# A change to a kernel

A Trainium2 kernel in Tile. Each change is traced through the code before it is run; then its result is given, and at the end why.

## The inputs

From the reference program:

~~~python
D_MODEL = 1024
BATCH = 1
SEQ = 256
DEPTH = 1
HEAD_DIM = 64
BLOCK = 128
DIL_PATTERNS = ((128, 1), (512, 4), (2048, 16))
N_DIL_GROUPS = 3
DIL_HEADS_PER_GROUP = 8
DIL_HEADS = N_DIL_GROUPS * DIL_HEADS_PER_GROUP
DIL_WIDTH = DIL_HEADS * HEAD_DIM
DIL_MERGED = DIL_HEADS_PER_GROUP * HEAD_DIM
SWA_WINDOW = 128
SWA_Q_HEADS = 16
SWA_KV_HEADS = 2
SWA_Q_WIDTH = SWA_Q_HEADS * HEAD_DIM
SWA_KV_WIDTH = SWA_KV_HEADS * HEAD_DIM
IN_WIDTHS = (DIL_WIDTH, DIL_WIDTH, DIL_WIDTH, SWA_Q_WIDTH, SWA_KV_WIDTH, SWA_KV_WIDTH, D_MODEL, D_MODEL)
IN_WIDTH = sum(IN_WIDTHS)
MOE_GROUPS = 4
EXPERTS_PER_GROUP = 8
N_EXPERTS = MOE_GROUPS * EXPERTS_PER_GROUP
TOP_K = 2
D_EXPERT = 512
RMS_EPS = 1e-6
kernel_name = 'hybrid_dilated_swa_sink_hiermoe_block'
_drawn_inputs = setup_inputs
def setup_inputs(seed: int = 0) -> dict:
    key = jax.random.key(seed)
    ks = jax.random.split(key, 20)
    f32 = jnp.float32
    def nrm(k, shape, fan_in):
        return jax.random.normal(k, shape, f32) * (fan_in ** -0.5)
    return {
        'x': jax.random.normal(ks[0], (BATCH, SEQ, D_MODEL), f32),
        'g_mix': 1.0 + 0.05 * jax.random.normal(ks[1], (DEPTH, D_MODEL), f32),
        'w_in': nrm(ks[2], (DEPTH, D_MODEL, IN_WIDTH), D_MODEL),
        'sinks': jax.random.normal(ks[3], (DEPTH, SWA_Q_HEADS), f32),
        'w_br_dil': nrm(ks[4], (DEPTH, DIL_MERGED, D_MODEL), DIL_MERGED),
        'w_br_swa': nrm(ks[5], (DEPTH, SWA_Q_WIDTH, D_MODEL), SWA_Q_WIDTH),
        'w_out': nrm(ks[6], (DEPTH, D_MODEL, D_MODEL), D_MODEL),
        'g_ffn': 1.0 + 0.05 * jax.random.normal(ks[7], (DEPTH, D_MODEL), f32),
        'w_group': nrm(ks[8], (DEPTH, D_MODEL, MOE_GROUPS), D_MODEL),
        'b_group': 0.01 * jax.random.normal(ks[9], (DEPTH, MOE_GROUPS), f32),
        'w_router': nrm(ks[10], (DEPTH, D_MODEL, N_EXPERTS), D_MODEL),
        'b_router': 0.01 * jax.random.normal(ks[11], (DEPTH, N_EXPERTS), f32),
        'w_e_gate': nrm(ks[12], (DEPTH, N_EXPERTS, D_MODEL, D_EXPERT), D_MODEL),
        'w_e_up': nrm(ks[13], (DEPTH, N_EXPERTS, D_MODEL, D_EXPERT), D_MODEL),
        'w_e_down': nrm(ks[14], (DEPTH, N_EXPERTS, D_EXPERT, D_MODEL), D_EXPERT),
        'g_final': 1.0 + 0.05 * jax.random.normal(ks[15], (D_MODEL,), f32),
    }
def setup_inputs(seed=0):
    import zlib
    import numpy as np
    out = dict(_drawn_inputs(seed))
    spreads = {}
    factors = {'b_group': 6.28, 'b_router': 3.94}
    for name, (base, spread) in spreads.items():
        noise = np.random.default_rng([zlib.crc32(name.encode()), seed]).standard_normal(out[name].shape)
        drawn = base * np.exp(spread * noise) if base else spread * noise
        out[name] = __import__('jax').numpy.asarray(drawn.astype(out[name].dtype))
    for name, factor in factors.items():
        out[name] = (out[name] * factor).astype(out[name].dtype)
    return out
~~~

## The kernel

This version passes the check below. Parts that the changes do not touch are left out, as marked.

~~~python
from contextlib import ExitStack
import numpy as np
import concourse.bass as bass
import concourse.tile as tile
from concourse import mybir
from concourse._compat import with_exitstack
F32 = mybir.dt.float32
F32R = mybir.dt.float32r
I32 = mybir.dt.int32
U32 = mybir.dt.uint32
AF = mybir.ActivationFunctionType
ALU = mybir.AluOpType
AX = mybir.AxisListType
P = 128
T = 256
D = 1024
NT = T // P
NK = D // P
EPS = 1e-6
# ... lines 20 to 30 stand in the diff
    d0 = p - c[:, :P]
    d1 = p + P - c
    def dist(delta, unit, back, ratio):
        ok = (delta >= 0) & (delta % unit == 0) & (delta <= back * unit)
        return np.where(ok, delta * ratio, BIG)
    ratio = [2.0 ** (-8.0 * g / 3.0) for g in range(3)]
    cols = [dist(d0, u, b, r) for u, b, r in zip(DIL_UNITS, DIL_BACK, ratio)]
    cols += [dist(d1, u, b, r) for u, b, r in zip(DIL_UNITS, DIL_BACK, ratio)]
    cols += [dist(d0, 1, 127, 1.0), dist(d1, 1, 127, 1.0)]
    big = np.concatenate(cols, axis=1)
# ... lines 41 to 47 stand in the diff
    qd = np.stack([-0.125 / _sig_dil(2 * a + half) for a in range(4)], axis=1)
    qs = np.stack([-0.125 / _sig_swa(2 * a + half) for a in range(8)], axis=1)
    small = np.concatenate([ident, tri, ones, count, eidx, gwt, qd, qs], axis=1)
    return small.astype(np.float32), big.astype(np.float32)
# ... lines 52 to 55 left out
C_ID, C_TRI, C_ONE, C_CNT, C_EIX, C_GWT, C_QD, C_QS = 0, 128, 256, 384, 512, 544, 548, 552
C_SMALL = 560
B_DIL0, B_DIL1, B_SWA0, B_SWA1 = 0, 384, 1152, 1280
C_BIG = 1536
@with_exitstack
def tile_hybrid_block(
    ctx: ExitStack,
    tc: tile.TileContext,
    x, g_mix, w_in, sinks, w_br_dil, w_br_swa, w_out, g_ffn, w_group, b_group,
    w_router, b_router, w_e_gate, w_e_up, w_e_down, g_final, c_small, c_big, out,
):
    nc = tc.nc
    x, w_in, out = x[0], w_in[0], out[0]
    w_br_dil, w_br_swa, w_out = w_br_dil[0], w_br_swa[0], w_out[0]
    w_group, w_router = w_group[0], w_router[0]
# ... lines 71 to 77 stand in the diff
        return ps.tile(shape, F32, tag=tag, name=name)
    def mm(o, lhsT, rhs, start, stop):
# ... lines 80 to 88 stand in the diff
    warm = sb.tile([P, 2], F32, tag="warm", name="warm")
    nc.gpsimd.memset(warm[:, 0:1], 1.0)
    nc.gpsimd.memset(warm[:, 1:2], EPS)
    eps = warm[:, 1:2]
    wout = sb.tile([P, 1], F32, tag="wout", name="wout")
# ... lines 94 to 100 stand in the diff
            src, k0, nk, c0, ncol = self.items[self.n]
            s = self.free.pop(0)
# ... lines 103 to 109 stand in the diff
            self.tiles[self.n] = (t, s)
            self.n += 1
    units = []
    items = []
    def unit(src, nk, c0, ncol, kind, arg=None):
        first = len(items)
        for k0 in range(0, nk, 4):
            items.append((src, k0, min(4, nk - k0), c0, ncol))
        units.append(dict(first=first, nk=nk, ncol=ncol, kind=kind, arg=arg))
    for g in range(3):
        unit(w_in, 8, O_QD + 512 * g, 512, "qd", g)
        unit(w_in, 8, O_KD + 512 * g, 512, "kd", g)
        unit(w_in, 8, O_VD + 512 * g, 512, "vd", g)
    unit(w_in, 8, O_KS, 256, "kvs")
    for j in range(2):
        unit(w_in, 8, O_QS + 512 * j, 512, "qs", j)
    for j in range(2):
        unit(w_in, 8, O_GD + 512 * j, 512, "gd", j)
    for j in range(2):
        unit(w_in, 8, O_GS + 512 * j, 512, "gs", j)
    for j in range(2):
        unit(w_br_dil, 4, 512 * j, 512, "brd", j)
    for j in range(2):
        unit(w_br_swa, 8, 512 * j, 512, "brs", j)
    for j in range(2):
# ... lines 135 to 158 stand in the diff
        u, kp = conv_next
        if u >= len(units):
            return
        un = units[u]
        n, half = un["first"] + kp // 2, kp % 2
        while stream.n <= n:
            stream.load()
# ... lines 166 to 172 stand in the diff
        V.tensor_tensor(out=w[:, 1, :, :ncol], in0=r, in1=w[:, 0, :, :ncol].bitcast(F32), op=ALU.subtract)
        wtiles[(u, kp)] = w
        last = kp == un["nk"] // 2 - 1
        if half == 1 or last:
            stream.free.append(s)
            stream.load()
        conv_next[:] = [u + 1, 0] if last else [u, kp + 1]
    convert.count = 0
    small = {}
    def sm(name, shape, dt=F32):
        return sb.tile(shape, dt, tag=name, name=name)
    gps = bank("T", [P, 512], "gps")
    PE.transpose(gps[:, 0:8], grow, ident[0:8, 0:8])
    for r in range(2):
        PE.transpose(gps[:, 8 + 4 * r:12 + 4 * r], frow[:, r::2], ident[0:4, 0:4])
# ... lines 188 to 192 left out
        A.activation(dst, ssq, AF.Sqrt, scale=1.0 / D, bias=eps)
# ... lines 194 to 200 left out
    V.tensor_tensor_reduce(out=ht[:, 1, :], in0=xt[:, 1, :], in1=xt[:, 1, :], scale=1.0, scalar=0.0,
                           op0=ALU.mult, op1=ALU.add, accum_out=ssq[:, 1:2])
    for t in range(NT):
        rstd_of(rs0[:, t:t + 1], ssq[:, t:t + 1])
    V.tensor_scalar(ht[:, 0, :], xt[:, 0, :], rs0[:, 0:1], None, op0=ALU.mult)
    A.activation(ht[:, 1, :], xt[:, 1, :], AF.Copy, scale=rs0[:, 1:2])
    for kq in range(4):
        pt = bank(("T", "V")[kq % 2], [P, 2, T], f"hps{kq}")
        for t in range(NT):
            for kk in range(2):
                k = 2 * kq + kk
                PE.transpose(pt[:, kk, t * P:(t + 1) * P], ht[:, t, k * P:(k + 1) * P], ident)
        for kk in range(2):
            k = 2 * kq + kk
            A.activation(hT_hi[:, k, :], pt[:, kk, :], AF.Copy, scale=gcol[:, k:k + 1])
# ... lines 216 to 231 stand in the diff
        bankn[0] ^= 1
        return bank(f"A{bankn[0]}", [P, 512], f"acc{acc.n}")
    acc.n = 0
    def three(o, a_hi, a_lo, b_hi, b_lo, start, stop):
        mm(o, a_hi, b_hi, start, False)
        mm(o, a_lo, b_hi, False, False)
        mm(o, a_hi, b_lo, False, stop)
    flip = [0]
    def copy_any(dst, src):
        flip[0] ^= 1
        if flip[0]:
            V.tensor_copy(dst, src)
        else:
            A.copy(dst, src)
    def evac(un, half, o):
        kind, arg = un["kind"], un["arg"]
# ... lines 248 to 262 stand in the diff
                V.tensor_copy(vs[t], tp[:, t * P:(t + 1) * P])
        elif kind in ("qs", "qd"):
            for cc in range(2):
                c = 2 * half + cc
                if kind == "qs":
                    dst, col = qs[:, 4 * arg + c, :], cs[:, C_QS + 4 * arg + c:C_QS + 4 * arg + c + 1]
                else:
                    dst, col = qk[arg][:, 0, c, :], cs[:, C_QD + c:C_QD + c + 1]
                V.tensor_scalar(dst, ov[:, cc, :], col, None, op0=ALU.mult)
        elif kind == "kd":
            A.copy(qk[arg][:, 1, 2 * half:2 * half + 2, :], ov)
        elif kind == "vd":
# ... lines 275 to 287 stand in the diff
            x2 = late["x2"]
            V.tensor_tensor(
                out=x2[:, half, 2 * arg:2 * arg + 2, :, :].rearrange("p k r c -> p k c r"),
                in0=o.rearrange("p (k c r) -> p k c r", k=2, r=2),
                in1=late["x"][:, half, 512 * arg:512 * arg + 512].rearrange("p (k c r) -> p k c r", k=2, r=2),
                op=ALU.add)
    def unit_steps(u):
        un = units[u]
        nkp = un["nk"] // 2
        kind = un["kind"]
        npass = 1 if kind == "kvs" else 2
        for half in range(npass):
            acc.n += 1
            o = acc()
            for kp in range(nkp):
# ... lines 303 to 336 left out
    def softmax(pt_, parts, sinkcols=None):
# ... lines 338 to 343 left out
        for i, (s, dist, scale, init) in enumerate(parts):
# ... lines 345 to 347 left out
            V.tensor_tensor_reduce(out=v, in0=s, in1=dist, scale=float(scale), scalar=init,
                                   op0=ALU.add, op1=ALU.min, accum_out=nm[:, i:i + 1])
            A.activation(v, v, AF.Exp, bias=nm[:, i:i + 1], scale=-1.0, accum_out=den[:, i:i + 1])
            views.append(v)
        if sinkcols is not None:
            es = sb.tile([P, 4], F32, tag="es", name=f"es{softmax.n}")
            V.tensor_tensor(out=es.rearrange("p (h q) -> p h q", h=2),
                            in0=nm.rearrange("p (h q) -> p h q", h=2),
                            in1=sinkcols.unsqueeze(2).to_broadcast([P, 2, 2]), op=ALU.add)
            A.activation(es, es, AF.Exp)
            V.tensor_tensor(out=den, in0=den, in1=es, op=ALU.add)
        V.reciprocal(den[:, 0:n], den[:, 0:n])
        for i, v in enumerate(views):
            V.tensor_scalar(v, v, den[:, i:i + 1], None, op0=ALU.mult)
    softmax.n = 0
    nsink = sm("nsink", [P, 16])
    V.tensor_scalar(nsink, sink, -1.0, None, op0=ALU.mult)
    def swa_pair(a):
        kv = a // 4
        sc = bank(f"S{a % 2}", [P, 2, 512], f"ssc{a}")
        for b in range(2):
            r = slice(64 * b, 64 * b + 64)
            mm(sc[:, b, 0:P], qs[r, a, 0:P], kx[kv][r, 0:P], True, True)
            mm(sc[:, b, P:P + T], qs[r, a, P:T], kx[kv][r, :], True, True)
        pp = sb.tile([P, 1152], F32, tag=f"P{a % 2}", name=f"sp{a}")
        parts = []
        for b in range(2):
            h = 2 * a + b
            parts.append((sc[:, b, 0:P], cb[:, B_SWA0:B_SWA0 + P], _sig_swa(h), nsink[:, h:h + 1]))
            parts.append((sc[:, b, P:P + T], cb[:, B_SWA1:B_SWA1 + T], _sig_swa(h), nsink[:, h:h + 1]))
        softmax(pp, parts, sink[:, 2 * a:2 * a + 2])
        yield
        pT = sb.tile([P, 1152], F32, tag=f"PT{a % 2}", name=f"spT{a}")
        for b in range(2):
            tp = bank("T", [P, 512], f"stp{a}_{b}")
# ... lines 383 to 389 stand in the diff
            mm(o[r, 0:T], vs[0][:, 64 * kv:64 * kv + 64], pT[:, 384 * b:384 * b + T], True, False)
        for b in range(2):
            r = slice(64 * b, 64 * b + 64)
            mm(o[r, P:T], vs[1][:, 64 * kv:64 * kv + 64], pT[:, 384 * b + T:384 * b + 384], False, True)
        ys_hi, ys_lo = late["ys_hi"], late["ys_lo"]
        A.copy(ys_hi[:, a, :], o[:, 0:T])
        V.tensor_tensor(out=ys_lo[:, a, :], in0=o[:, 0:T], in1=ys_hi[:, a, :].bitcast(F32), op=ALU.subtract)
        yield
    def dil_slot(i):
        a, b = i // 2, i % 2
        r = slice(64 * b, 64 * b + 64)
        s0 = bank("S0", [P, 2, 512], f"ds0_{i}").rearrange("p b c -> p (b c)")
        s1 = bank("S1", [P, 2, 512], f"ds1_{i}").rearrange("p b c -> p (b c)")
        for g in range(3):
            mm(s0[:, g * P:(g + 1) * P], qk[g][r, 0, a, 0:P], qk[g][r, 1, a, 0:P], True, True)
        for g in range(3):
            mm(s1[:, g * T:(g + 1) * T], qk[g][r, 0, a, P:T], qk[g][r, 1, a, :], True, True)
        pp = sb.tile([P, 1152], F32, tag=f"P{i % 2}", name=f"dp{i}")
        softmax(pp, [(s0[:, 0:384], cb[:, B_DIL0:B_DIL0 + 384], _sig_dil(i), BIG),
                     (s1[:, 0:768], cb[:, B_DIL1:B_DIL1 + 768], _sig_dil(i), BIG)])
        yield
        pT = sb.tile([P, 1152], F32, tag=f"PT{i % 2}", name=f"dpT{i}")
        for g in range(3):
            tp = bank("T", [P, 512], f"dtp{i}_{g}")
            PE.transpose(tp[:, 0:P], pp[:, g * P:(g + 1) * P], ident)
# ... lines 415 to 421 stand in the diff
        for g in range(3):
            hc = slice((g * 8 + i) * 64, (g * 8 + i) * 64 + 64)
            mm(o[r, 0:T], vd[0][:, hc], pT[:, 384 * g:384 * g + T], g == 0, False)
            mm(o[r, P:T], vd[1][:, hc], pT[:, 384 * g + T:384 * g + 384], False, g == 2)
        if b == 1:
# ... lines 427 to 440 stand in the diff
        live = True
        for _ in main:
            credit += ratio
            while live and credit >= 1.0:
                credit -= 1.0
                live = next(side, "end") != "end"
        while live:
            live = next(side, "end") != "end"
    def steps_of(kinds):
        for u, un in enumerate(units):
            if un["kind"] in kinds:
                yield from unit_steps(u)
    chunk_items = []
    for e in range(NE):
        for k2 in range(4):
# ... lines 456 to 466 stand in the diff
                    t[:, j * 1024:(j + 1) * 1024],
                    src[e, 256 * i:256 * (i + 1), :].rearrange("(p r) c -> p (r c)", r=2))
        else:
            eng.dma_start(
                t.rearrange("p (c o) -> p c o", c=2),
                w_e_down[e, 256 * i:256 * (i + 1), :].rearrange("(c p) o -> p c o", p=P))
    def next_slot(name):
        nchunk[0] += 1
        return slot(ring[(nchunk[0] - 1) % len(ring)], [P, 2048], name)
    def prefetch(n):
        for _ in range(n):
            m = nchunk[0]
            if m >= len(chunk_items):
                return
            e, what, i = chunk_items[m]
            t = next_slot(f"ew{m}")
            fill(t, e, what, i)
            chunks[(e, what, i)] = t
    rs2 = sm("rs2", [P, 2])
    ss2 = sm("ss2", [P, 2, 2])
    gate = sm("gate", [P, NT, NE])
    asg = sm("asg", [P, NT, NE])
    pos = sm("pos", [P, NT, NE])
    rt = {}
    def route_half(t, hh):
        x2 = late["x2"]
        if hh == 0:
            rt["x2T", t] = sb.tile([P, 1152], F32, tag=f"PT{t}", name=f"x2T{t}")
            rt["junk", t] = sb.tile([P, 1152], F32, tag=f"P{t}", name=f"junk{t}")
        x2T, junk = rt["x2T", t], rt["junk", t]
        A.activation(junk[:, 0:512], x2[:, t, 2 * hh:2 * hh + 2].rearrange("p k r c -> p (k r c)"), AF.Square,
                     accum_out=ss2[:, t, hh:hh + 1])
        tp = bank(("T", "V")[hh], [P, 512], f"xtp{t}_{hh}")
        for j in range(4):
            kr = 4 * hh + j
            PE.transpose(tp[:, j * P:(j + 1) * P], x2[:, t, kr // 2, kr % 2, :], ident)
        V.tensor_copy(x2T[:, hh * 512:hh * 512 + 256], tp[:, 0:256])
        A.copy(x2T[:, hh * 512 + 256:hh * 512 + 512], tp[:, 256:512])
    def route_rstd(t):
        V.tensor_tensor(out=ss2[:, t, 0:1], in0=ss2[:, t, 0:1], in1=ss2[:, t, 1:2], op=ALU.add)
        rstd_of(rs2[:, t:t + 1], ss2[:, t, 0:1])
    def route_logits(t, hh):
        if hh == 0:
            rt["lp", t] = bank(f"S{t}", [P, 2, 512], f"lp{t}")[:, 0, :]
        lp, x2T = rt["lp", t], rt["x2T", t]
        for kr in range(4 * hh, 4 * hh + 4):
            mm(lp[:, 0:NG + NE], x2T[:, kr * P:(kr + 1) * P], wr[:, kr // 2, kr % 2, :], kr == 0, kr == 7)
    def route_pick(t):
        lg = sm(f"lg{t}", [P, NG + NE])
        V.scalar_tensor_tensor(out=lg, in0=rt["lp", t][:, 0:NG + NE], scalar=rs2[:, t:t + 1], in1=rb,
                               op0=ALU.mult, op1=ALU.add)
        gm = sm(f"gm{t}", [P, 8])
        oh = sm(f"oh{t}", [P, 8])
        V.tensor_reduce(gm[:, 0:1], lg[:, 0:NG], axis=AX.X, op=ALU.max)
        V.scalar_tensor_tensor(out=oh[:, 0:4], in0=lg[:, 0:NG], scalar=gm[:, 0:1], in1=cs[:, C_GWT:C_GWT + 4],
                               op0=ALU.is_ge, op1=ALU.mult)
        V.tensor_reduce(gm[:, 1:2], oh[:, 0:4], axis=AX.X, op=ALU.max)
        V.tensor_scalar(oh[:, 4:8], oh[:, 0:4], gm[:, 1:2], -BIG, op0=ALU.not_equal, op1=ALU.mult)
        me = sm(f"me{t}", [P, NE])
        V.tensor_tensor(out=me.rearrange("p (g e) -> p g e", g=NG),
                        in0=lg[:, NG:].rearrange("p (g e) -> p g e", g=NG),
                        in1=oh[:, 4:8].unsqueeze(2).to_broadcast([P, NG, 8]), op=ALU.add)
# ... lines 529 to 537 left out
        V.scalar_tensor_tensor(out=asg[:, t, :], in0=eix, scalar=f8[:, 1:2], in1=a1, op0=ALU.is_equal, op1=ALU.add)
# ... lines 539 to 544 left out
        V.scalar_tensor_tensor(out=pos[:, t, :], in0=pp_[:, 0:NE], scalar=1.0, in1=asg[:, t, :], op0=ALU.add, op1=ALU.mult)
        rt["pick", t] = (lg, gm, oh, t8, a1)
    def route_gates(t):
        lg, gm, oh, t8, a1 = rt["pick", t]
        wv = sm(f"wv{t}", [P, 8])
        V.tensor_scalar(gm[:, 2:3], gm[:, 0:1], -1.0, None, op0=ALU.mult)
        A.activation(oh[:, 0:4], lg[:, 0:NG], AF.Exp, bias=gm[:, 2:3], accum_out=wv[:, 0:1])
        V.tensor_tensor(out=wv[:, 1:2], in0=t8[:, 1:2], in1=t8[:, 0:1], op=ALU.subtract)
        A.activation(wv[:, 2:3], wv[:, 1:2], AF.Exp)
        V.scalar_tensor_tensor(out=wv[:, 3:4], in0=wv[:, 2:3], scalar=1.0, in1=wv[:, 0:1], op0=ALU.add, op1=ALU.mult)
        V.reciprocal(wv[:, 4:5], wv[:, 3:4])
        V.tensor_tensor(out=wv[:, 5:6], in0=wv[:, 4:5], in1=wv[:, 2:3], op=ALU.mult)
        a2 = sm(f"a2{t}", [P, NE])
        V.tensor_tensor(out=a2, in0=asg[:, t, :], in1=a1, op=ALU.subtract)
        V.tensor_scalar(a1, a1, wv[:, 4:5], None, op0=ALU.mult)
# ... lines 560 to 585 stand in the diff
        if i == 9:
            route_half(0, 0)
        elif i == 10:
# ... lines 589 to 602 left out
    prefetch(11)
    overi = sm("overi", [1, 1], I32)
    gov = sm("gov", [P, NT, NE])
    def count():
        cp = bank("V", [P, 512], "cnt")
        for t in range(NT):
            mm(cp[:, 0:NE], cs[:, C_ONE:C_ONE + P], asg[:, t, :], t == 0, t == NT - 1)
        cmax = sm("cmax", [P, 1])
        over = sm("over", [P, 1])
        V.tensor_reduce(cmax, cp[:, 0:NE], axis=AX.X, op=ALU.max)
        V.tensor_scalar(over, cmax, float(CAP), None, op0=ALU.is_gt)
        V.tensor_copy(overi, over[0:1, :])
        V.scalar_tensor_tensor(out=gov, in0=pos, scalar=float(CAP), in1=gate, op0=ALU.is_gt, op1=ALU.mult)
    ws = [sb.tile([P, 1152], F32, tag=f"P{i}", name=f"ws{i}") for i in range(2)]
    yacc = [bank(f"S{t}", [P, 2, 512], f"yacc{t}") for t in range(NT)]
# ... lines 618 to 636 stand in the diff
                in0=g.rearrange("p (j c) -> p j c", j=4),
                in1=fcol.rearrange("p k r -> p (k r)")[:, 4 * hh:4 * hh + 4].unsqueeze(2).to_broadcast([P, 4, P]),
                op=ALU.mult)
            yield
    def scatter_matrix(e):
        dd = ws[e % 2][:, 256:512].rearrange("p (t s) -> p t s", t=NT)
        for t in range(NT):
            V.tensor_scalar(dd[:, t, :], cs[:, C_CNT:C_CNT + P], pos[:, t, e:e + 1], None, op0=ALU.is_equal)
        cp_ = bank("T", [P, 512], f"ct{e}")
        for t in range(NT):
            PE.transpose(cp_[:, t * P:(t + 1) * P], dd[:, t, :], ident)
        for t in range(NT):
            mm(cp_[:, T:T + 1], dd[:, t, :], gate[:, t, e:e + 1], t == 0, t == NT - 1)
        ct = sb.tile([P, T], F32R, tag=f"ct{e % 2}", name=f"cts{e}")
        gsl = sb.tile([P, 1], F32, tag=f"gsl{e % 2}", name=f"gsl{e}")
        V.tensor_copy(ct, cp_[:, 0:T])
        V.tensor_copy(gsl, cp_[:, T:T + 1])
# ... lines 654 to 700 stand in the diff
        rv = nc.values_load(overi[0:1, 0:1], min_val=0, max_val=1)
        keys = sorted(k for k in chunks)[-6:]
        tl = [chunks[k] for k in keys]
        with tc.If(rv > 0):
            h2T, wg, wd0, wd1, misc = tl[0], tl[1], tl[2], tl[3], tl[4]
            dg = misc[:, 0:256]
            aT = misc[:, 256:1280].rearrange("p (j t) -> p j t", j=4)
            ysc = misc[:, 1280:1792]
            gc = misc[:, 1792:1794]
            sgl = misc[:, 1794:2048]
            for t in range(NT):
                V.tensor_scalar(dg[:, t * P:(t + 1) * P], ident, rs2[:, t:t + 1], None, op0=ALU.mult)
            for kr in range(8):
                o = bank("T", [P, 512], f"ov{kr}")
                for t in range(NT):
                    mm(o[:, t * P:(t + 1) * P], x2[:, t, kr // 2, kr % 2, :], dg[:, t * P:(t + 1) * P], True, True)
                V.tensor_scalar(h2T[:, kr * T:(kr + 1) * T], o[:, 0:T], fcol[:, kr // 2, kr % 2:kr % 2 + 1], None,
                                op0=ALU.mult)
            wgv = wg.rearrange("p (u k r c) -> p u k r c", u=2, k=4, r=2)
            with tc.For_i(0, NE, 1) as e:
# ... lines 721 to 733 stand in the diff
                    o = bank("T", [P, 512], f"og{j}")
                    for u in range(2):
                        for kr in range(8):
                            mm(o[:, u * T:(u + 1) * T], wgv[:, u, kr // 2, kr % 2, :], h2T[:, kr * T:(kr + 1) * T],
                               kr == 0, kr == 7)
                    A.activation(aT[:, j, :], o[:, 0:T], AF.Silu)
                    V.tensor_tensor(out=aT[:, j, :], in0=aT[:, j, :], in1=o[:, T:2 * T], op=ALU.mult)
                for t in range(NT):
                    for g in range(2):
                        o = bank("V", [P, 512], f"od{t}{g}")
                        for c in range(4):
                            wd = (wd0, wd1)[c // 2].rearrange("p (c o) -> p c o", c=2)
                            mm(o, aT[:, c, t * P:(t + 1) * P], wd[:, c % 2, 512 * g:512 * g + 512], c == 0, c == 3)
                        V.tensor_scalar(ysc, o, gc[:, t:t + 1], None, op0=ALU.mult)
                        mm(yacc[t][:, g, :], ident, ysc, False, False)
            for k, t in zip(keys, tl):
                fill(t, *k)
    def run(g, n=1):
        for _ in range(n):
            next(g, None)
    GENERAL_AT = 16
    for _ in gather(0):
        pass
    for t in range(NT):
        route_gates(t)
    count()
    fin = gat = iter(())
# ... lines 761 to 768 stand in the diff
        if e == 0:
            for t in range(NT):
                for g in range(2):
                    mm(yacc[t][:, g, :], ident, x2[:, t, 2 * g:2 * g + 2, :, :].rearrange("p k r c -> p k c r"),
                       True, False)
        run(gu, 3)
        prefetch(4)
        fin = finish(e)
        cts[e] = scatter_matrix(e)
        run(fin)
        run(gat)
        run(fin)
        prefetch(2)
# ... lines 782 to 788 stand in the diff
    for t in range(NT):
        y = yacc[t].rearrange("p g c -> p (g c)")
        A.activation(zq[:, t * D:(t + 1) * D], y, AF.Square, accum_out=ss2[:, t, 0:1])
        rstd_of(rs2[:, t:t + 1], ss2[:, t, 0:1])
        for g in range(2):
# ... lines 794 to 800 stand in the diff
    import concourse.bacc as bacc
    from concourse.bass_utils import run_bass_kernel_spmd
    nc = bacc.Bacc("TRN2", target_bir_lowering=False, num_devices=1)
    arrays, args = {}, []
    def given(name, a):
        a = np.ascontiguousarray(a)
        arrays[name] = a
        args.append(nc.dram_tensor(name, a.shape, mybir.dt.from_np(a.dtype), kind="ExternalInput").ap())
# ... lines 809 to 813 left out
    args.append(nc.dram_tensor("out_0_dram", inputs["x"].shape, F32, kind="ExternalOutput").ap())
# ... lines 815 to 818 left out
~~~

## The check

Each version is built for the chip and then run in the instruction-level simulator with its race detector on. The run must end, and the outputs must be finite and agree with the reference within bounds. A version can fail by a data race, a semaphore race, a deadlock, NaN or inf, wrong values, a read of memory that it has not written, or a refusal by the build. The simulator fills memory that was never written with NaN and refuses most reads of bytes that still belong to an earlier tile. Tile gives a tile its slot at its first write; tiles of one tag take their slots in the order in which the code first writes them, while other ready work may be reordered; a deadlock over slots is found when the kernel is built.

## Change 1, to the kernel above

~~~diff
--- before.py
+++ after.py
@@ -20,11 +20,13 @@
 NE = 32
 NG = 4
 HID = 512
-CAP = 64
+CAP = 32
+REP = P // CAP
 DIL_UNITS = (1, 4, 16)
 DIL_BACK = (128, 128, 128)
 O_QD, O_KD, O_VD, O_QS, O_KS, O_VS, O_GD, O_GS = 0, 1536, 3072, 4608, 5632, 5760, 5888, 6912
 BIG = 1e30
+NSLOT = 22
 def _constants():
     p = np.arange(P)[:, None]
     c = np.arange(2 * P)[None, :]
@@ -41,7 +43,7 @@
     ident = np.eye(P)
     tri = (p < np.arange(P)[None, :]).astype(np.float64)
     ones = np.ones((P, P))
-    count = np.tile(np.arange(1, CAP + 1)[None, :], (P, 2))
+    count = np.tile(np.arange(1, CAP + 1)[None, :], (P, REP))
     eidx = np.tile(np.arange(NE)[None, :], (P, 1))
     gwt = np.tile(np.array([8.0, 4.0, 2.0, 1.0])[None, :], (P, 1))
     half = np.arange(P) // 64
@@ -71,7 +73,7 @@
     w_e_gate, w_e_up, w_e_down = w_e_gate[0], w_e_up[0], w_e_down[0]
     sb = ctx.enter_context(tc.tile_pool(name="sb", bufs=1))
     ps = ctx.enter_context(tc.tile_pool(name="ps", bufs=1, space=bass.MemoryType.PSUM))
-    V, A, PE = nc.vector, nc.scalar, nc.tensor
+    V, A, PE, SP = nc.vector, nc.scalar, nc.tensor, nc.sync
     def slot(i, shape, name, dt=F32):
         return sb.tile(shape, dt, tag=f"s{i}", name=name)
     def bank(tag, shape, name):
@@ -80,9 +82,9 @@
         PE.matmul(o, lhsT, rhs, start=start, stop=stop, skip_group_check=True)
     xt = slot(0, [P, NT, D], "xt")
     for t in range(NT):
-        nc.sync.dma_start(xt[:, t, :], x[t * P:(t + 1) * P, :])
+        SP.dma_start(xt[:, t, :], x[t * P:(t + 1) * P, :])
     cs = sb.tile([P, C_SMALL], F32, tag="cs", name="cs")
-    nc.sync.dma_start(cs, c_small)
+    SP.dma_start(cs, c_small)
     ident = cs[:, C_ID:C_ID + P]
     grow = sb.tile([8, P], F32, tag="ct1", name="grow")
     frow = sb.tile([4, 2 * P], F32, tag="ct0", name="frow")
@@ -94,7 +96,7 @@
     A.activation(wout, warm[:, 0:1], AF.Sqrt)
     class Stream:
         def __init__(self, items):
-            self.items, self.tiles, self.n, self.free = items, {}, 0, [18, 19, 20, 21]
+            self.items, self.tiles, self.n, self.free = items, {}, 0, [16, 17, 18, 19]
         def load(self):
             if self.n >= len(self.items):
                 return
@@ -103,7 +105,7 @@
             t = slot(s, [P, 4, 512], f"w{self.n}")
             step = 2 if self.n == 0 else nk
             for j in range(0, nk, step):
-                nc.sync.dma_start(
+                SP.dma_start(
                     t[:, j:j + step, :ncol],
                     src[(k0 + j) * P:(k0 + j + step) * P, c0:c0 + ncol].rearrange("(k p) c -> p k c", p=P),
                 )
@@ -135,24 +137,24 @@
         unit(w_out, 8, 512 * j, 512, "out", j)
     stream = Stream(items)
     stream.load()
-    nc.sync.dma_start(grow, g_mix[0].rearrange("(k p) -> k p", p=P))
-    nc.sync.dma_start(frow, g_ffn[0].rearrange("(k c) -> k c", c=2 * P))
+    SP.dma_start(grow, g_mix[0].rearrange("(k p) -> k p", p=P))
+    SP.dma_start(frow, g_ffn[0].rearrange("(k c) -> k c", c=2 * P))
     for _ in range(3):
         stream.load()
-    cb = slot(13, [P, C_BIG], "cb")
-    nc.sync.dma_start(cb, c_big)
+    cb = slot(9, [P, C_BIG], "cb")
+    SP.dma_start(cb, c_big)
     sink = sb.tile([P, 16], F32, tag="sink", name="sink")
-    nc.sync.dma_start(sink, sinks[0:1, :].to_broadcast([P, 16]))
+    SP.dma_start(sink, sinks[0:1, :].to_broadcast([P, 16]))
     wr = sb.tile([P, 4, 2, NG + NE], F32, tag="wr", name="wr")
     with nc.allow_non_contiguous_dma(reason="router weights: rows of 16 and 128 bytes, once"):
         for k2 in range(4):
-            nc.sync.dma_start(
+            SP.dma_start(
                 wr[:, k2, :, 0:NG], w_group[k2 * 256:(k2 + 1) * 256, :].rearrange("(p r) c -> p r c", r=2))
-            nc.sync.dma_start(
+            SP.dma_start(
                 wr[:, k2, :, NG:], w_router[k2 * 256:(k2 + 1) * 256, :].rearrange("(p r) c -> p r c", r=2))
     rb = sb.tile([P, NG + NE], F32, tag="rb", name="rb")
-    nc.sync.dma_start(rb[:, 0:NG], b_group[0:1, :].to_broadcast([P, NG]))
-    nc.sync.dma_start(rb[:, NG:], b_router[0:1, :].to_broadcast([P, NE]))
+    SP.dma_start(rb[:, 0:NG], b_group[0:1, :].to_broadcast([P, NG]))
+    SP.dma_start(rb[:, NG:], b_router[0:1, :].to_broadcast([P, NE]))
     conv_next = [0, 0]
     wtiles = {}
     def convert():
@@ -166,7 +168,7 @@
         raw, s = stream.tiles[n]
         nk = 2
         ncol = un["ncol"]
-        w = slot(14 + convert.count % 4, [P, 2, 2, 512], f"wh{u}_{kp}", F32R)
+        w = slot(12 + convert.count % 4, [P, 2, 2, 512], f"wh{u}_{kp}", F32R)
         convert.count += 1
         r = raw[:, 2 * half:2 * half + nk, :ncol]
         A.copy(w[:, 0, :, :ncol], r)
@@ -216,16 +218,14 @@
             V.scalar_tensor_tensor(
                 out=hT_lo[:, k, :], in0=pt[:, kk, :], scalar=gcol[:, k:k + 1],
                 in1=hT_hi[:, k, :].bitcast(F32), op0=ALU.mult, op1=ALU.subtract)
-    gd = slot(4, [P, 8, T], "gd")
-    gs = slot(5, [P, 8, T], "gs")
-    qk = [slot(6 + g, [P, 2, 4, T], f"qk{g}") for g in range(3)]
-    vd = [slot(9 + t, [P, 1536], f"v{t}") for t in range(NT)]
+    qk = [slot(4 + g, [P, 2, 4, T], f"qk{g}") for g in range(3)]
+    vd = [slot(7 + t, [P, 1536], f"v{t}") for t in range(NT)]
     kxt = sb.tile([P, 2, T], F32, tag="yh", name="kx")
     vst = sb.tile([P, 2, P], F32, tag="yl", name="vs")
     kx = [kxt[:, j, :] for j in range(2)]
     vs = [vst[:, t, :] for t in range(NT)]
-    qs = slot(11, [P, 8, T], "qs")
-    yd = slot(12, [P, 2, 4, T], "yd", F32R)
+    qs = slot(10, [P, 8, T], "qs")
+    yd = slot(11, [P, 2, 4, T], "yd", F32R)
     late = {}
     bankn = [0]
     def acc():
@@ -248,15 +248,15 @@
         ov = o.rearrange("p (c t) -> p c t", c=2)
         if kind in ("gd", "gs"):
             c = 4 * arg + 2 * half
-            copy_any((gd if kind == "gd" else gs)[:, c:c + 2, :], ov)
+            copy_any(late[kind][:, c:c + 2, :], ov)
         elif kind == "kvs":
             vT = sb.tile([P, T], F32, tag="ct0", name="vT")
             A.copy(kx[0][0:64, :], ov[0:64, 0, :])
             A.copy(kx[1][64:128, :], ov[64:128, 0, :])
             V.tensor_copy(vT, ov[:, 1, :])
-            nc.sync.dma_start(kx[0][64:128, :], kx[0][0:64, :])
-            nc.sync.dma_start(kx[1][0:64, :], kx[1][64:128, :])
-            tp = bank("V", [P, 512], "vsT")
+            SP.dma_start(kx[0][64:128, :], kx[0][0:64, :])
+            SP.dma_start(kx[1][0:64, :], kx[1][64:128, :])
+            tp = bank("T", [P, 512], "vsT")
             for t in range(NT):
                 PE.transpose(tp[:, t * P:(t + 1) * P], vT[:, t * P:(t + 1) * P], ident)
             for t in range(NT):
@@ -275,13 +275,14 @@
             A.copy(vd[half][:, 512 * arg:512 * arg + 512], o)
         elif kind == "brd":
             c = 4 * arg + 2 * half
-            V.tensor_tensor(out=gd[:, c:c + 2, :], in0=gd[:, c:c + 2, :], in1=ov, op=ALU.mult)
+            g = late["gd"][:, c:c + 2, :]
+            V.tensor_tensor(out=g, in0=g, in1=ov, op=ALU.mult)
         elif kind == "brs":
             c = 4 * arg + 2 * half
             m_hi, m_lo = late["m_hi"], late["m_lo"]
-            g = gs[:, c:c + 2, :]
+            g = late["gs"][:, c:c + 2, :]
             V.tensor_tensor(out=g, in0=g, in1=ov, op=ALU.mult)
-            V.tensor_tensor(out=g, in0=g, in1=gd[:, c:c + 2, :], op=ALU.add)
+            V.tensor_tensor(out=g, in0=g, in1=late["gd"][:, c:c + 2, :], op=ALU.add)
             A.copy(m_hi[:, c:c + 2, :], g)
             V.tensor_tensor(out=m_lo[:, c:c + 2, :], in0=g, in1=m_hi[:, c:c + 2, :].bitcast(F32), op=ALU.subtract)
         elif kind == "out":
@@ -383,7 +384,7 @@
             for j in range(3):
                 PE.transpose(tp[:, j * P:(j + 1) * P], pp[:, 384 * b + j * P:384 * b + (j + 1) * P], ident)
             copy_any(pT[:, 384 * b:384 * b + 384], tp[:, 0:384])
-        yield
+            yield
         o = bank("V", [P, 512], f"spv{a}")
         for b in range(2):
             r = slice(64 * b, 64 * b + 64)
@@ -415,7 +416,7 @@
             for j in range(2):
                 PE.transpose(tp[:, (j + 1) * P:(j + 2) * P], pp[:, 384 + g * T + j * P:384 + g * T + (j + 1) * P], ident)
             copy_any(pT[:, 384 * g:384 * g + 384], tp[:, 0:384])
-        yield
+            yield
         if b == 0:
             late["dpv"] = bank("V", [P, 512], f"dpv{a}")
         o = late["dpv"]
@@ -427,14 +428,23 @@
             A.copy(yd[:, 0, a, :], o[:, 0:T])
             V.tensor_tensor(out=yd[:, 1, a, :], in0=o[:, 0:T], in1=yd[:, 0, a, :].bitcast(F32), op=ALU.subtract)
         yield
-    def pipelined(gens):
+    def pipelined(gens, parts):
         gens = list(gens)
         n = len(gens)
         for i in range(n + 2):
-            for lag in range(3):
-                j = i - lag
-                if 0 <= j < n:
-                    next(gens[j])
+            if i < n:
+                next(gens[i])
+                yield
+            mid = gens[i - 1] if 0 < i <= n else None
+            if mid:
+                next(mid)
+                yield
+            if i >= 2:
+                for _ in gens[i - 2]:
+                    yield
+            if mid:
+                for _ in range(parts - 1):
+                    next(mid)
                     yield
     def interleave(main, side, ratio):
         credit = 0.0
@@ -456,11 +466,11 @@
             chunk_items.append((e, 0, k2))
         for h in range(2):
             chunk_items.append((e, 1, h))
-    ring = [1, 8, 9, 11, 13, 12, 6, 7, 4, 5, 20, 21, 18, 19, 14, 15, 16, 17, 2, 3, 10]
+    ring = [1] + list(range(20, NSLOT)) + [7, 8, 10, 9, 4, 5, 6, 18, 19, 16, 17, 12, 13, 14, 15, 2, 3, 11]
     chunks = {}
     nchunk = [0]
     def fill(t, e, what, i, eng=None):
-        eng = eng or nc.sync
+        eng = eng or SP
         if what == 0:
             for j, src in enumerate((w_e_gate, w_e_up)):
                 eng.dma_start(
@@ -560,26 +570,28 @@
         V.scalar_tensor_tensor(out=gate[:, t, :], in0=a2, scalar=wv[:, 5:6], in1=a1, op0=ALU.mult, op1=ALU.add)
     for _ in range(4):
         convert()
+    prefetch(NSLOT - 19)
     for _ in steps_of(("qd", "kd", "vd")):
         pass
-    prefetch(1)
-    interleave(steps_of(("kvs", "qs", "gd")), pipelined(dil_slot(i) for i in range(8)), 24.0 / 34.0)
+    late["gd"] = slot(0, [P, 8, T], "gd")
+    interleave(steps_of(("kvs", "qs", "gd")), pipelined((dil_slot(i) for i in range(8)), 3), 40.0 / 34.0)
     prefetch(2)
-    late["x"] = slot(10, [P, NT, D], "x_again")
-    nc.sync.dma_start(late["x"], x.rearrange("(t p) d -> p t d", p=P))
-    A.activation(gd, gd, AF.Sigmoid)
-    late["ys_hi"] = slot(6, [P, 8, T], "ys_hi", F32R)
-    late["ys_lo"] = slot(7, [P, 8, T], "ys_lo", F32R)
+    A.activation(late["gd"], late["gd"], AF.Sigmoid)
+    late["ys_hi"] = slot(4, [P, 8, T], "ys_hi", F32R)
+    late["ys_lo"] = slot(5, [P, 8, T], "ys_lo", F32R)
+    late["gs"] = slot(6, [P, 8, T], "gs")
     V.tensor_tensor(out=wr, in0=wr, in1=fcol.unsqueeze(3).to_broadcast([P, 4, 2, NG + NE]), op=ALU.mult)
-    interleave(steps_of(("gs", "brd")), pipelined(swa_pair(a) for a in range(8)), 24.0 / 23.0)
-    prefetch(3)
-    A.activation(gs, gs, AF.Sigmoid)
+    interleave(steps_of(("gs", "brd")), pipelined((swa_pair(a) for a in range(8)), 2), 32.0 / 23.0)
+    prefetch(2)
+    A.activation(late["gs"], late["gs"], AF.Sigmoid)
     A.activation(wout, warm[:, 0:1], AF.Sqrt)
+    late["x"] = slot(11, [P, NT, D], "x_again")
+    SP.dma_start(late["x"], x.rearrange("(t p) d -> p t d", p=P))
     late["m_hi"] = slot(2, [P, 8, T], "m_hi", F32R)
     late["m_lo"] = slot(3, [P, 8, T], "m_lo", F32R)
     for _ in steps_of(("brs",)):
         pass
-    prefetch(4)
+    prefetch(3)
     late["x2"] = x2 = slot(0, [P, NT, 4, 2, P], "x2")
     outs = steps_of(("out",))
     for i, _ in enumerate(outs):
@@ -618,19 +630,22 @@
     xeT = {}
     started = [False]
     def gather(e0):
-        dp = ws[(e0 // 2) % 2][:, 0:256]
-        xe = sb.tile([P, 1152], F32, tag=f"PT{(e0 // 2) % 2}", name=f"xe{e0}")
+        q = e0 // REP % 2
+        dp = ws[q][:, 0:256].rearrange("p (t s) -> p t s", t=NT)
+        xe = sb.tile([P, 1152], F32, tag=f"PT{q}", name=f"xe{e0}")
         for t in range(NT):
-            for ee in range(2):
-                V.tensor_scalar(dp[:, t * 128 + ee * 64:t * 128 + ee * 64 + 64], cs[:, C_CNT:C_CNT + 64],
-                                pos[:, t, e0 + ee:e0 + ee + 1], rs2[:, t:t + 1], op0=ALU.is_equal, op1=ALU.mult)
-        xeT[e0 // 2] = xe
+            V.tensor_tensor(
+                out=dp[:, t, :].rearrange("p (e s) -> p e s", e=REP),
+                in0=cs[:, C_CNT:C_CNT + P].rearrange("p (e s) -> p e s", e=REP),
+                in1=pos[:, t, e0:e0 + REP].unsqueeze(2).to_broadcast([P, REP, CAP]), op=ALU.is_equal)
+            V.tensor_scalar(dp[:, t, :], dp[:, t, :], rs2[:, t:t + 1], None, op0=ALU.mult)
+        xeT[e0 // REP] = xe
         for hh in range(2):
             g = bank("TV"[hh] if e0 == 0 else "T", [P, 512], f"ga{e0}_{hh}")
             for t in range(NT):
                 for j in range(4):
                     kr = 4 * hh + j
-                    mm(g[:, j * P:(j + 1) * P], x2[:, t, kr // 2, kr % 2, :], dp[:, t * 128:t * 128 + 128],
+                    mm(g[:, j * P:(j + 1) * P], x2[:, t, kr // 2, kr % 2, :], dp[:, t, :],
                        t == 0 and j == 0, t == NT - 1)
             V.tensor_tensor(
                 out=xe[:, hh * 512:(hh + 1) * 512].rearrange("p (j c) -> p j c", j=4),
@@ -654,47 +669,48 @@
         return ct, gsl
     def gateup(e):
         gu = bank(f"A{e % 2}", [P, 512], f"gu{e}")
-        xe = xeT[e // 2]
+        xe = xeT[e // REP]
+        s0 = (e % REP) * CAP
         for k2 in range(4):
             w = chunks[(e, 0, k2)].rearrange("p (u r c) -> p u r c", u=2, r=2)
             for r in range(2):
                 kr = 2 * k2 + r
-                for j in range(2):
-                    mm(gu[64 * j:64 * j + 64, :], xe[:, kr * P + (e % 2) * 64:kr * P + (e % 2) * 64 + 64],
-                       w[:, :, r, 256 * j:256 * j + 256], kr == 0, kr == 7)
+                for j in range(REP):
+                    mm(gu[CAP * j:CAP * j + CAP, 0:256], xe[:, kr * P + s0:kr * P + s0 + CAP],
+                       w[:, :, r, P * j:P * j + P], kr == 0, kr == 7)
             if k2 == 3:
-                ac = ws[e % 2][:, 512:768]
-                A.activation(ac, gu[:, 0:256], AF.Silu)
-                V.tensor_tensor(out=ac, in0=ac, in1=gu[:, 256:512], op=ALU.mult)
+                ac = ws[e % 2][:, 512:640]
+                A.activation(ac, gu[:, 0:P], AF.Silu)
+                V.tensor_tensor(out=ac, in0=ac, in1=gu[:, P:2 * P], op=ALU.mult)
                 acts[e] = ac
             yield
     acts = {}
     def finish(e):
         ac = acts.pop(e)
         tp = bank("T", [P, 512], f"atp{e}")
-        for b in range(2):
-            PE.transpose(tp[:, b * P:(b + 1) * P], ac[:, b * P:(b + 1) * P], ident)
-        aT = ws[e % 2][:, 768:1024]
-        V.tensor_copy(aT, tp[:, 0:256])
+        PE.transpose(tp[:, 0:P], ac, ident)
+        aT = ws[e % 2][:, 640:768]
+        V.tensor_copy(aT, tp[:, 0:P])
         yield
         dn = bank("V", [P, 512], f"dn{e}")
         for c in range(4):
-            j, b = c // 2, c % 2
             w = chunks[(e, 1, c // 2)].rearrange("p (c o) -> p c o", c=2)
-            for g in range(2):
-                mm(dn[64 * g:64 * g + 64, :], aT[:, b * P + 64 * j:b * P + 64 * j + 64],
-                   w[:, c % 2, 512 * g:512 * g + 512], c == 0, c == 3)
+            for g in range(REP):
+                mm(dn[CAP * g:CAP * g + CAP, 0:256], aT[:, CAP * c:CAP * c + CAP],
+                   w[:, c % 2, 256 * g:256 * g + 256], c == 0, c == 3)
         ct, gsl = cts.pop(e)
-        y_hi = sb.tile([P, 512], F32R, tag="yh", name=f"y_hi{e}")
-        y_lo = sb.tile([P, 512], F32R, tag="yl", name=f"y_lo{e}")
-        A.activation(y_hi, dn, AF.Copy, scale=gsl)
-        V.scalar_tensor_tensor(out=y_lo, in0=dn, scalar=gsl, in1=y_hi.bitcast(F32), op0=ALU.mult, op1=ALU.subtract)
+        y_hi = sb.tile([P, 256], F32R, tag="yh", name=f"y_hi{e}")
+        y_lo = sb.tile([P, 256], F32R, tag="yl", name=f"y_lo{e}")
+        A.activation(y_hi, dn[:, 0:256], AF.Copy, scale=gsl)
+        V.scalar_tensor_tensor(out=y_lo, in0=dn[:, 0:256], scalar=gsl, in1=y_hi.bitcast(F32),
+                               op0=ALU.mult, op1=ALU.subtract)
         yield
         for t in range(NT):
-            for g in range(2):
-                r = slice(64 * g, 64 * g + 64)
-                for i, yy in enumerate((y_hi, y_lo)):
-                    mm(yacc[t][:, g, :], ct[r, t * P:(t + 1) * P], yy[r, :], False, e == NE - 1 and i == 1)
+            for i, yy in enumerate((y_hi, y_lo)):
+                for g in range(REP):
+                    r = slice(CAP * g, CAP * g + CAP)
+                    mm(yacc[t][:, g // 2, (g % 2) * 256:(g % 2) * 256 + 256], ct[r, t * P:(t + 1) * P], yy[r, :],
+                       False, e == NE - 1 and i == 1)
         yield
     cts = {}
     def general():
@@ -721,13 +737,13 @@
                 for t in range(NT):
                     V.tensor_copy(gc[:, t:t + 1], gov[:, t, bass.ds(e, 1)])
                 for i, wd in enumerate((wd0, wd1)):
-                    nc.sync.dma_start(
+                    SP.dma_start(
                         wd.rearrange("p (c o) -> p c o", c=2),
                         w_e_down[bass.ds(e, 1), 256 * i:256 * (i + 1), :].rearrange("a (c p) o -> p (a c) o", p=P))
                 for j in range(4):
                     for u, src in enumerate((w_e_gate, w_e_up)):
                         for k2 in range(4):
-                            nc.sync.dma_start(
+                            SP.dma_start(
                                 wgv[:, u, k2],
                                 src[bass.ds(e, 1), 256 * k2:256 * (k2 + 1), j * P:(j + 1) * P].rearrange(
                                     "a (p r) c -> p (a r) c", r=2))
@@ -761,8 +777,8 @@
     for e in range(NE):
         if e == GENERAL_AT:
             general()
-        if e % 2 == 0 and e + 2 < NE:
-            gat = gather(e + 2)
+        if e % REP == 0 and e + REP < NE:
+            gat = gather(e + REP)
         gu = gateup(e)
         run(gu)
         run(fin)
@@ -782,7 +798,7 @@
         if e == NE - 1:
             A.activation(wout, warm[:, 0:1], AF.Sqrt)
             gf = next_slot("gf")
-            nc.sync.dma_start(gf[:, 0:D], g_final.rearrange("(a d) -> a d", a=1).to_broadcast([P, D]))
+            SP.dma_start(gf[:, 0:D], g_final.rearrange("(a d) -> a d", a=1).to_broadcast([P, D]))
     run(fin)
     zq = next_slot("zq")
     zo = next_slot("zo")
@@ -794,7 +810,7 @@
             c = slice(t * D + g * 512, t * D + g * 512 + 512)
             V.scalar_tensor_tensor(out=zo[:, c], in0=yacc[t][:, g, :], scalar=rs2[:, t:t + 1],
                                    in1=gf[:, g * 512:g * 512 + 512], op0=ALU.mult, op1=ALU.mult)
-            nc.sync.dma_start(out[t * P:(t + 1) * P, g * 512:(g + 1) * 512], zo[:, c])
+            SP.dma_start(out[t * P:(t + 1) * P, g * 512:(g + 1) * 512], zo[:, c])
 _INS = ["x", "g_mix", "w_in", "sinks", "w_br_dil", "w_br_swa", "w_out", "g_ffn", "w_group", "b_group",
         "w_router", "b_router", "w_e_gate", "w_e_up", "w_e_down", "g_final"]
 def kernel(**inputs):
~~~

### Trace

1. The hunks in order.
- `CAP` 64 to 32, `REP = 4`, `NSLOT = 22`; `count` tiled 4 times, still 128 columns at `C_CNT`.
- `SP` aliases `nc.sync` throughout.
- Stream slots 18..21 become 16..19; `cb` goes to s9; conversion slots become 12..15.
- `qk` s4..6, `vd` s7..8, `qs` s10, `yd` s11; `gd`, `gs` become `late` tiles in s0, s6.
- `vsT` moves from bank V to bank T.
- The `yield` in `swa_pair` and `dil_slot` moves inside the transpose loop; `pipelined` takes `parts`.
- New `ring`; prefetch counts 3, 2, 2, 3 (then the unchanged 11); `ys_hi`, `ys_lo` s4, s5; `x_again` s11.
- `gather`: four experts per call.
- `gateup`, `finish`: four column tiles of 32 partitions; `ac`, `aT` 128 wide; `y_hi`, `y_lo` 256 wide.
- The scatter into `yacc[t]`: four row tiles, loops swapped.
- Main loop steps by `REP`.

2. Generators. `dil_slot` yields 1 + 3 + 1 times. `pipelined` gives gen j one `next` at i=j, then 1 + (parts-1) = 3 at i=j+1, then drains it at i=j+2. `swa_pair` has 1 + 2 + 1 with parts 2. For n=8, i=8 has mid = gens[7], i=9 drains gens[7]. Totals are 40 and 32, matching the ratios. Is `P{i%2}` overwritten early? Gen i's softmax comes after gen i-2's transposes, all issued at i-1. Gen i-1 writes `PT{(i-1)%2}` while gen i-2 reads the other parity, and gen i-3 was drained at i-1. Each T tile has its copy before the `yield`. No tag cycle forms.

3. Timing of `kvs`. The old ratio was 24/34, the new 40/34; does attention run before its inputs? `dil_slot` reads `qk`, `vd`, written before the interleave. `swa_pair` reads `qs`, `kx`, `vs`, finished in the first interleave. `dpv` lives across two slots in bank V; `vsT` now sits in T, with transposes and copies inside one `evac`, so it cannot split that group.

4. Slots against the ring `[1,20,21,7,8,10,9,4,5,6,18,19,16,17,12,13,14,15,2,3,11]`, 21 entries.
- `prefetch(3)`: s1, s20, s21. s20 and s21 have no other tenant. s1's earlier tenant (`ht` by elimination) is allocated in lines left out; its printed reads are the early transposes. The fill on SP waits for them; they need x, `cs`, `grow` and `frow`, issued earlier on SP.
- `gd` in s0: `xt` was last read for `ht`. `x2` takes s0 after `brs`, the last reader of `gd`.
- `prefetch(2)`: s7, s8, after `vd`'s last reads.
- s4, s5, s6 take `ys_hi`, `ys_lo`, `gs` after the last `qk` read.
- Second `prefetch(2)`: s10 (`qs`), s9 (`cb`), after the swa loop.
- `x_again` in s11 follows `brd`. `brd` reads `yd`, complete since the first interleave. Its SP DMA waits on `brd` matmuls whose weights were issued earlier.
- `prefetch(3)`: s4, s5, s6 after `brs`.
- `prefetch(11)`: the last 11 entries, after `out`. 3+2+2+3+11 = 21, a full ring.
No new slot number exceeds 21, so SBUF does not grow.

5. Ring in the expert loop. Each expert prefetches 4 + 2 chunks. At e=0, chunks 21..24 reuse slots of chunks 0..3, read by `gateup(0)` just before; 25, 26 reuse chunks 4, 5, read by the second `run(fin)`. The same offset holds for every e, since 6e+21 minus 21 is 6e.

6. `gather`. `gather(e+4)` at e=0 writes `PT1` while experts 0..3 read `PT0`; at e=4 it writes `PT0`, last read by `gateup(3)`. It needs two `run(gat)`, and four trips are available. `dp[:, t, :]` column e·32+s is 1 where `pos == s+1`, then scaled by `rs2`. The tensor_tensor has two SBUF inputs, both from partition 0. `dp` is columns 0:256 of `ws[q]`, apart from 256:512, 512:640, 640:768. At e=28, e+4=32 stops it.

7. `gateup`. j=0..3 writes partitions 32j..32j+31, columns 0:256 = (gate 128, up 128) of hidden block j. Starts 0, 32, 64, 96 are the positions the Trainium skill, TensorE: Matmul & The Clock Gate, lists for tiles. Each `kr == 0` start clears only its own quadrant, so the four groups are independent. That page notes a hardware bug for quadrant 3 only in its xbus table and reports 4×4 packing measured; the build is not shown to refuse it. `ac[32j+s, c]` transposes to `aT[c, 32j+s]`; `aT[:, 32c:32c+32]` pairs with down rows 128c+p in `w[:, c % 2]` of chunk c//2. `dn` partitions 32g+s hold output columns 256g..256g+255. `scatter_matrix` compares all 128 `C_CNT` columns, so `ct` and `gsl` repeat four times along partitions. The arithmetic agrees.

8. The scatter. `mm(yacc[t][:, g // 2, (g % 2) * 256:...], ct[r, ...], yy[r, :], False, ...)` with `r = slice(32g, 32g+32)`. `yacc[t]` is `[P, 2, 512]` fp32: index 0 is one 2 KiB bank, index 1 the next. At e=0, t=0, i=0:
- g=0: rows 0..31, bank 0, bytes 0..1023.
- g=1: rows 32..63, bank 0, bytes 1024..2047.
- g=2: rows 64..95, bank 1, bytes 0..1023.
- g=3: rows 96..127, bank 1, bytes 1024..2047.
Each output spans all 128 partitions. Before the change g=0 (rows 0..63) wrote bank 0 and g=1 (rows 64..127) bank 1, one row tile per bank. Now g=0 and g=1 are different row tiles writing the same bank and quadrants, back to back on PE.

9. Does anything order them? Their column ranges are disjoint, so no data dependency links them; both read `ct` and `y_hi`, ready before g=0. Tile gives two TensorE instructions queue order only, and both halves belong to one tile. The Trainium skill, PSUM — Partial Sum Buffer, states that different row tiles may not access one bank at the same time, that software must synchronise them, and that such writes to one bank and quadrant raise the collision error. Matmuls of distinct row groups run concurrently, so in-order start does not separate them. No line closes this: a bank conflict at the first `finish(0)` scatter, and at every expert after.

10. Remaining places. The swa and dil score matmuls keep their row tile per bank. In `dil_slot`, slots 2a and 2a+1 use rows 0..63 and 64..127 on tag S0, as separate tiles ordered by release. `CAP = 32` makes `general()` more likely to run: the mean load is 16 tokens per expert, and `gov` takes `pos > 32`, which `dd` never matches. Its body changes only by the alias. Seeds at `e == 0` set the written bits of both banks before any scatter.

11. Weighing. Slots, generators and indices close. A build refusal of the tile at partition 96, or of the shared bank, is possible but unsupported by the printed lines. The shared-bank writes from row tiles 0 and 32 in step 8 occur on every schedule. The forecast is a PSUM bank conflict reported as a race.

Verdict before the run: it fails with a data race (chance of passing: 14 in 100).

### Result

The version failed with a data race.

~~~text
PsumBankConflict: PSUM bank conflict (core 0): PE WRITE(yacc0_3202) and the earlier PE WRITE(yacc0_3202) both use PSUM bank 4, partitions 0-31, and nothing orders them: the earlier instruction is PE instruction #2172 and engine PE is only synchronized with PE instructions through #2164. PSUM collision: two Tensor Engine matmuls from different row tiles (stationary operands at SBUF partitions 0 and 32, tiling mode 32x128) write the same PSUM bank quadrant (partitions 0-127 and 0-127) without ordering. The PE array runs different row tiles of one tiling mode concurrently; on trn2 this is NRT error 1004 (PSUM_COLLISION) at 4 or more fp32 columns per matmul and silently wrong sums at 1-2 columns.
Prior Instruction I-3376 :  PE Matmult wait:S[Activation_49]>=227 out=[dt.float32@yacc0_3202_set:[[1024, 128], [1, 256]]] in=[dt.float32r@y_hi0_3357_set:[[256, 32], [1, 256]], dt.float32r@cts0_3318_set:[[256, 32], [1, 128]]] start_tensor_calc=False stop_tensor_calc=False tile_size=(32, 128) tile_position=(0, 0) 
Current Instruction I-3377 :  PE Matmult out=[dt.float32@yacc0_3202_set+256:[[1024, 128], [1, 256]]] in=[dt.float32r@y_hi0_3357_set+8192:[[256, 32], [1, 256]], dt.float32r@cts0_3318_set+8192:[[256, 32], [1, 128]]] start_tensor_calc=False stop_tensor_calc=False tile_size=(32, 128) tile_position=(32, 0) 
~~~

## Trying a fix

Step 8 of the trace found this, and step 9 that nothing orders it: I-3376 is `g=0`, position (0, 0); I-3377 is `g=1`, position (32, 0), column offset 256. Both write `yacc0_3202` in bank 4, with PE synchronized only through #2164. The fix below gives each bank one row tile in the scatter.

~~~diff
--- before.py
+++ after.py
@@ -627,4 +627,8 @@
         V.scalar_tensor_tensor(out=gov, in0=pos, scalar=float(CAP), in1=gate, op0=ALU.is_gt, op1=ALU.mult)
     ws = [sb.tile([P, 1152], F32, tag=f"P{i}", name=f"ws{i}") for i in range(2)]
+    par = ws[0][:, 768:770]
+    V.memset(par, 0.0)
+    for g in range(REP):
+        V.memset(par[CAP * g:CAP * g + CAP, g % 2:g % 2 + 1], 1.0)
     yacc = [bank(f"S{t}", [P, 2, 512], f"yacc{t}") for t in range(NT)]
     xeT = {}
@@ -664,7 +668,7 @@
             mm(cp_[:, T:T + 1], dd[:, t, :], gate[:, t, e:e + 1], t == 0, t == NT - 1)
         ct = sb.tile([P, T], F32R, tag=f"ct{e % 2}", name=f"cts{e}")
-        gsl = sb.tile([P, 1], F32, tag=f"gsl{e % 2}", name=f"gsl{e}")
+        gsl = sb.tile([P, 2], F32, tag=f"gsl{e % 2}", name=f"gsl{e}")
         V.tensor_copy(ct, cp_[:, 0:T])
-        V.tensor_copy(gsl, cp_[:, T:T + 1])
+        V.tensor_tensor(out=gsl, in0=par, in1=cp_[:, T:T + 1].to_broadcast([P, 2]), op=ALU.mult)
         return ct, gsl
     def gateup(e):
@@ -700,16 +704,17 @@
                    w[:, c % 2, 256 * g:256 * g + 256], c == 0, c == 3)
         ct, gsl = cts.pop(e)
-        y_hi = sb.tile([P, 256], F32R, tag="yh", name=f"y_hi{e}")
-        y_lo = sb.tile([P, 256], F32R, tag="yl", name=f"y_lo{e}")
-        A.activation(y_hi, dn[:, 0:256], AF.Copy, scale=gsl)
-        V.scalar_tensor_tensor(out=y_lo, in0=dn[:, 0:256], scalar=gsl, in1=y_hi.bitcast(F32),
-                               op0=ALU.mult, op1=ALU.subtract)
+        y_hi = sb.tile([P, 512], F32R, tag="yh", name=f"y_hi{e}")
+        y_lo = sb.tile([P, 512], F32R, tag="yl", name=f"y_lo{e}")
+        for h in range(2):
+            hc = slice(256 * h, 256 * h + 256)
+            A.activation(y_hi[:, hc], dn[:, 0:256], AF.Copy, scale=gsl[:, h:h + 1])
+            V.scalar_tensor_tensor(out=y_lo[:, hc], in0=dn[:, 0:256], scalar=gsl[:, h:h + 1],
+                                   in1=y_hi[:, hc].bitcast(F32), op0=ALU.mult, op1=ALU.subtract)
         yield
         for t in range(NT):
-            for i, yy in enumerate((y_hi, y_lo)):
-                for g in range(REP):
-                    r = slice(CAP * g, CAP * g + CAP)
-                    mm(yacc[t][:, g // 2, (g % 2) * 256:(g % 2) * 256 + 256], ct[r, t * P:(t + 1) * P], yy[r, :],
-                       False, e == NE - 1 and i == 1)
+            for g in range(2):
+                r = slice(64 * g, 64 * g + 64)
+                for i, yy in enumerate((y_hi, y_lo)):
+                    mm(yacc[t][:, g, :], ct[r, t * P:(t + 1) * P], yy[r, :], False, e == NE - 1 and i == 1)
         yield
     cts = {}
~~~

Rows 0..63 now write only index 0 of `yacc[t]` and rows 64..127 only index 1, as before the change. `par` zeroes the half of `y_hi` and `y_lo` that a quadrant does not own, so each 64-row sum equals the two 32-row ones. `yl` returns to its former 2 KiB and the mask sits in unused `ws[0]` columns. The remaining risks are the broadcast of a PSUM column and a fault in `general()` that the race hid. Passing is more likely than not. Chance of passing: 77 in 100.

The patched version passed the check.

The pass confirms that no check in the simulator objects once rows 0..63 and 64..127 keep separate banks in the scatter; the patched version was not run on a chip. The patch cures the fault. It gives up the scatter's four 32-row tiles: the matmuls again take 64 rows and 512 columns, half of each `y_hi` and `y_lo` row being zeros. `CAP = 32`, `gateup` and the down products keep four column tiles. The printed code shows no other place to mend.

## Why change 1 failed

The rule comes from the Trainium skill, PSUM — Partial Sum Buffer: different row tiles may not write one bank at once, and software must order them. The earlier kernel was protected by `yacc[t][:, g, :]` with `r = slice(64 * g, 64 * g + 64)`, which gave each 64-row tile its own bank. By that page a chip would be harmed: error 1004 at 4 or more fp32 columns, and the failing matmuls write 256 (not run on a chip).

The trace in hindsight. The forecast before the run of the change was right, and steps 8 and 9 decided it; both hold. Step 1's "Main loop steps by `REP`" is false: the loop stays `for e in range(NE)`, and only the call to `gather` steps by `REP`. The result settles step 11's doubt: the build accepted both the tile at partition 96 and the shared bank, and no slot deadlock was found at build (steps 2, 4, 5). Step 4 rested on left-out lines for s1's tenant ("`ht` by elimination") and for s20 and s21 having no other tenant. The trace named no second fault, and the patched version's pass showed none.

To carry over. When a change splits a matmul's contraction into more row tiles, compute the PSUM bank of each tile's output. Give row tiles of one tiling mode that write the same quadrants a bank each, or make the later tile's write wait until the earlier tile's write has completed; disjoint columns and PE queue order do not separate them.
